# A change to a kernel

A Trainium2 kernel in raw Bass. Each change is traced through the code before it is run; then its result is given, and at the end why.

## The inputs

From the reference program:

~~~python
D_MODEL = 1024
BATCH = 1
SEQ = 128
DEPTH = 2
DEC_BATCH = 1
DEC_SEQ = 512
PAST_LEN = 128
GRID_W = 64
Q_BLOCK = 128
ROPE_THETA = 10000.0
DIFF_HEADS = 4
DIFF_HEAD_DIM = 64
DIFF_V_DIM = 2 * DIFF_HEAD_DIM
DIFF_QK_WIDTH = DIFF_HEADS * 2 * DIFF_HEAD_DIM
DIFF_WIDTH = DIFF_HEADS * DIFF_V_DIM
GQA_HEADS = 8
GQA_KV_HEADS = 2
GQA_HEAD_DIM = 64
GQA_GROUP = GQA_HEADS // GQA_KV_HEADS
GQA_WIDTH = GQA_HEADS * GQA_HEAD_DIM
GQA_KV_WIDTH = GQA_KV_HEADS * GQA_HEAD_DIM
FOURIER_GROUPS = 4
FOURIER_GROUP_DIM = 128
FOURIER_WIDTH = FOURIER_GROUPS * FOURIER_GROUP_DIM
N_BRANCH = 3
BRANCH_WIDTH = 512
IN_SIZES = (DIFF_QK_WIDTH, DIFF_QK_WIDTH, DIFF_WIDTH, GQA_WIDTH, GQA_KV_WIDTH, GQA_KV_WIDTH,
            FOURIER_WIDTH, N_BRANCH * D_MODEL)
IN_COLS = sum(IN_SIZES)
PEER_HEADS = 8
PEER_KEYS = 128
PEER_EXPERTS = PEER_KEYS * PEER_KEYS
PEER_QUERY_DIM = 128
PEER_HALF = PEER_QUERY_DIM // 2
PEER_TOPK = 16
PEER_CHUNK = 128
DEEPNORM_ALPHA = (2 * DEPTH) ** 0.25
def setup_inputs(seed: int = 0) -> dict:
    key = jax.random.key(seed)
    ks = jax.random.split(key, 24)
    def nrm(k, shape, scale):
        return jax.random.normal(k, shape, jnp.float32) * scale
    d = D_MODEL
    return {
        'x_prompt': nrm(ks[0], (BATCH, SEQ, d), 1.0),
        'x_sample': nrm(ks[1], (DEC_BATCH, DEC_SEQ, d), 1.0),
        'cache_diff_k': nrm(ks[2], (DEC_BATCH, DEPTH, PAST_LEN, DIFF_HEADS, 2 * DIFF_HEAD_DIM), 1.0),
        'cache_diff_v': nrm(ks[3], (DEC_BATCH, DEPTH, PAST_LEN, DIFF_HEADS, DIFF_V_DIM), 1.0),
        'cache_gqa_k': nrm(ks[4], (DEC_BATCH, DEPTH, PAST_LEN, GQA_KV_HEADS, GQA_HEAD_DIM), 1.0),
        'cache_gqa_v': nrm(ks[5], (DEC_BATCH, DEPTH, PAST_LEN, GQA_KV_HEADS, GQA_HEAD_DIM), 1.0),
        'c': nrm(ks[6], (DEC_BATCH, d), 1.0),
        'c_ctx': nrm(ks[7], (d,), 1.0),
        'w_mod': nrm(ks[8], (DEPTH, d, 6 * d), 0.5 * d ** -0.5),
        'b_mod': nrm(ks[9], (DEPTH, 6 * d), 0.01),
        'w_in': nrm(ks[10], (DEPTH, d, IN_COLS), d ** -0.5),
        'diff_lam': nrm(ks[11], (DEPTH, 4, DIFF_HEAD_DIM), 0.1),
        'diff_norm_g': 1.0 + nrm(ks[12], (DEPTH, DIFF_V_DIM), 0.01),
        'q_norm_g': 1.0 + nrm(ks[13], (DEPTH, GQA_HEAD_DIM), 0.01),
        'k_norm_g': 1.0 + nrm(ks[14], (DEPTH, GQA_HEAD_DIM), 0.01),
        'w_branch': nrm(ks[15], (DEPTH, N_BRANCH, BRANCH_WIDTH, d), DEEPNORM_BETA * BRANCH_WIDTH ** -0.5),
        'w_out': nrm(ks[16], (DEPTH, d, d), DEEPNORM_BETA * d ** -0.5),
        'ln_g': 1.0 + nrm(ks[17], (DEPTH, 2, d), 0.01),
        'ln_b': nrm(ks[18], (DEPTH, 2, d), 0.01),
        'peer_wq': nrm(ks[19], (DEPTH, d, PEER_HEADS * PEER_QUERY_DIM), d ** -0.5),
        'peer_subkeys': nrm(ks[20], (DEPTH, PEER_HEADS, 2, PEER_KEYS, PEER_HALF), PEER_HALF ** -0.5),
        'peer_u': nrm(ks[21], (DEPTH, PEER_EXPERTS, d), d ** -0.5),
        'peer_v': nrm(ks[22], (DEPTH, PEER_EXPERTS, d), DEEPNORM_BETA),
    }
def setup_inputs(seed=0):
    import zlib
    import numpy as np
    out = dict(_drawn_inputs(seed))
    spreads = {}
    factors = {'cache_diff_k': 7.599,
     'cache_diff_v': 7.265,
     'cache_gqa_k': 8.0,
     'cache_gqa_v': 8.0,
     'b_mod': 3.993,
     'diff_lam': 8.0,
     'diff_norm_g': 8.0,
     'q_norm_g': 8.0,
     'k_norm_g': 5.68}
    for name, (base, spread) in spreads.items():
        noise = np.random.default_rng([zlib.crc32(name.encode()), seed]).standard_normal(out[name].shape)
        drawn = base * np.exp(spread * noise) if base else spread * noise
        out[name] = __import__('jax').numpy.asarray(drawn.astype(out[name].dtype))
    for name, factor in factors.items():
        out[name] = (out[name] * factor).astype(out[name].dtype)
    return out
~~~

## The kernel

This version passes the check below. Parts that the changes do not touch are left out, as marked.

~~~python
from contextlib import ExitStack
from dataclasses import dataclass
import concourse.bass as bass
from concourse import mybir
from concourse.alu_op_type import AluOpType as ALU
F32 = mybir.dt.float32
F32R = mybir.dt.float32r
U32 = mybir.dt.uint32
BF16 = mybir.dt.bfloat16
ACT = mybir.ActivationFunctionType
AX = mybir.AxisListType
P = 128
D = 1024
KC = D // P
LAYERS = 2
NT = 5
T = NT * P
TILES = ((0, 1, 2), (3, 4))
FIRST = (0, 3)
COLS = (3 * P, 2 * P)
# ... lines 21 to 27 left out
RING = 4
SLOT = 2048
# ... lines 30 to 36 left out
MERGE_A, OUT_A = 37, 55
MERGE_B, WQA, MERGE_B2, OUT_B, SUB, WQB, PEER = 59, 62, 66, 81, 85, 86, 90
NB = KEYS // 2
PER_LAYER = PEER + 2 * NB
def merge_slot(group, n):
    if group == 0:
        return MERGE_A + n
    return MERGE_B + n if n < HALF else MERGE_B2 + n - HALF
def out_slot(group, k):
    return (OUT_A, OUT_B)[group] + k
POSITION = [n % RING for n in range(MERGE_A)] \
# ... lines 48 to 50 left out
FILLS = [POSITION.count(p) for p in range(RING + 1)]
# ... lines 52 to 64 left out
PAIR_STEPS = N_UNIT // 2
TILE_PAIRS = UNITS // 2
N_T = 3 * TILE_PAIRS + 6 * (PAIR_STEPS - TILE_PAIRS)
# ... lines 68 to 75 stand in the diff
NS = 2
ND = NT - NS
TD = ND * P
D0 = NS * P
# ... lines 80 to 89 left out
PHASES = 2 * NS
GB = 8
PER_TURN = 16
TURNS = P // PER_TURN
# ... lines 94 to 114 left out
    return 0 if t in TILES[0] else 1
def out_step(group, k):
    return (0, 4 * len(TILES[0]))[group] + len(TILES[group]) * k
# ... lines 118 to 124 stand in the diff
            return ctx.enter_context(nc.semaphore(name))
        slab_floats = 53200
        slab_at = -(-nc.sbuf_base // 32) * 32
# ... lines 128 to 139 left out
        sidx, _ = at("sidx", [NS, P], row_at, U32)
        sgate, _ = at("sgate", [NS, P], row_at + NS * P)
# ... lines 142 to 159 left out
        ring, o = at("ring", [RING, SLOT], o)
        ht_at = o
        hT, o = at("hT", [KC, T], o)
# ... lines 163 to 166 left out
        ring_lo, _ = at("ring_lo", [RING, SLOT], ring_at, F32R)
        hT_lo, _ = at("hT_lo", [KC, T], ht_at, F32R)
# ... lines 169 to 193 left out
        ring_4, _ = at("ring_4", [SLOT], ck_at + SLOT)
        ring_4_lo, _ = at("ring_4_lo", [SLOT], ck_at + SLOT, F32R)
        rot, _ = at("rot", [4, 1024], tmp_at)
        in_hi = [at("in_hi0", [SLOT], f_at, F32R)[0],
                 at("in_hi1", [SLOT], tmp_at + 4224, F32R)[0]]
# ... lines 199 to 203 left out
        mhi = [at("mhi0", [SLOT], z_at + 3 * D, F32R)[0], at("mhi1", [SLOT], ck_at, F32R)[0]]
# ... lines 205 to 252 left out
        qT2_a, _ = at("qT2_a", [8, COLS[0]], k_at)
# ... lines 254 to 274 left out
        set_a = Picked(work_a, pairs_a, whole_a, cand16_a, sif16_a, sv_a, si_a, sif_a, idx_a, pv_a, pi_a, pif_a, pw_a, pm_a)
        set_c = Picked(work_a, pairs_a, whole_a, cand16_a, sif16_a, sv_a, si_a, sif_a, idx, pv_a, pi_a, pif_a, pw_a, pm_a)
        set_b = Picked(work, pairs, whole, cand16, sif16, sv, si, sif, idx, pv, pi, pif, pw, pm)
# ... lines 278 to 291 left out
        hT_hi, o = at("hT_hi", [KC, TD], q2_at, F32R)
# ... lines 293 to 298 left out
        ring_hi[1], o = at("ring_hi1", [SLOT], score_at, F32R)
# ... lines 300 to 324 left out
        slot_full = [sem(f"slot_full{i}") for i in range(RING + 1)]
# ... lines 326 to 374 left out
        h_hi_ready = sem("h_hi_ready")
        h_lo_ready = sem("h_lo_ready")
# ... lines 377 to 382 stand in the diff
        mT_hi_ready = sem("mT_hi_ready")
        mT_lo_ready = sem("mT_lo_ready")
        mg_full = sem("mg_full")
        sg_ready = sem("sg_ready")
        mg_done = sem("mg_done")
        out_full = sem("out_full")
# ... lines 389 to 408 left out
        hhi_ready = sem("hhi_ready")
# ... lines 410 to 430 left out
        def wait_slot(eng, l, n, extra=0):
            p = POSITION[n]
            eng.wait_ge(slot_full[p], 16 * (l * FILLS[p] + POSITION[:n].count(p) + 1 + extra))
# ... lines 434 to 438 left out
        for g in range(2):
            merges = []
            for n in range(6):
                done = 24 * g + 4 * n
                merges += [(mg_full, N_MG, done + 2), (mg_full, N_MG, done + 4), (mg_full, N_MG, done + 4)]
            outs = [(out_full, N_OUT, out_step(g, k + 1)) for k in range(4)]
            if g == 0:
                last_use += merges + outs
            else:
                last_use += merges[:HALF] + [(q_full, N_Q, 4 + k + 1) for k in range(4)] + merges[HALF:] + outs
# ... lines 449 to 461 left out
        def split_slot(group, g):
            return out_slot(group, g - 12) if g >= 12 else merge_slot(group, 3 * (g // 2) + 2 * (g % 2))
        def slot_at(n):
            return ring_4[:, :] if POSITION[n] == RING else ring[:, POSITION[n], :]
        def slot_lo_at(n):
            return ring_4_lo[:, :] if POSITION[n] == RING else ring_lo[:, POSITION[n], :]
        @block.sync
        def _(sp):
            def load(l, n):
# ... lines 471 to 478 stand in the diff
                    elif RING not in POSITION[:n] and POSITION[n] == RING:
                        sp.wait_ge(o_full, layer_at(l, N_UNIT, N_UNIT))
                    else:
# ... lines 482 to 493 stand in the diff
                                 ).then_inc(g_loaded[u], 16)
                sp.wait_ge(g_stored[0], layer_at(l, 16 * ND, 16 * ND))
                sp.wait_ge(g_early, 16 * (l + 1))
                load_g(0, 0)
                load_g(1, 1)
                sp.wait_ge(h_full, layer_at(l, 2 * NB, 2))
                sp.wait_ge(g_stored[1], layer_at(l, 16 * ND, 16 * ND))
                load(l, PEER + RING)
                with sp.Fori(0, NB // 2 - 2) as i:
                    for u in range(4):
                        b2 = u // 2
                        if u % 2 == 0:
                            sp.wait_ge(h_full, l * (2 * NB) + i * 4 + 2 * (b2 + 2))
                        else:
                            sp.wait_ge(v_full, l * NB + i * 2 + (b2 + 1))
                        sp.dma_start(ring[:, (RING + 1 + u) % RING, :],
                                     weights[bass.ds(l * PER_LAYER + i * 4 + (PEER + RING + 1 + u), 1)]
                                     .rearrange("o p f -> (o p) f")
                                     ).then_inc(slot_full[(RING + 1 + u) % RING], 16)
                        if u % 2 == 0:
                            sp.wait_ge(weighed, l * NB + i * 2 + (b2 + 1))
                            load_g(i * 2 + (2 + b2), b2)
                for s in range(2 * NB - 3, 2 * NB):
                    old = s - RING
                    if old % 2:
                        sp.wait_ge(h_full, layer_at(l, 2 * NB, 2 * ((old + 1) // 2 + 1)))
                    else:
                        sp.wait_ge(v_full, layer_at(l, NB, old // 2))
                    load(l, PEER + s)
                    if s < 2 * NB - 1:
                        b = s - (2 * NB - 3) + NB - 2
                        sp.wait_ge(weighed, layer_at(l, NB, b - 1))
                        load_g(b, b % 2)
            sp.wait_ge(layer_done, LAYERS)
            sp.dma_start(y.rearrange("t p d -> p t d"), x[:, :, :]).then_inc(y_stored, 16)
            sp.wait_ge(y_stored, 16)
        @block.gpsimd
        def _(pool):
# ... lines 532 to 534 left out
            for l in range(LAYERS):
# ... lines 536 to 542 left out
                pool.dma_start(one(x_wait).rearrange("o t p d -> p (o t) d"), x[:, :, :]).then_inc(x_away, 16)
                for k in range(N_IN):
                    p = POSITION[IN_SLOT[k]]
# ... lines 546 to 548 left out
                pool.wait_ge(blk_ready, layer_at(l, N_BLK, 2))
                pool.dma_start(one(new_gk).rearrange("o p n -> (o p) n"), zk[:, 0, :]).then_inc(kv_stored, 16)
                pool.wait_ge(z_ready, layer_at(l, N_Z, 5 * 9))
# ... lines 552 to 571 stand in the diff
                    if n == GB // 2:
                        pool.wait_ge(g_stored[1], layer_at(l, 16 * ND, 16 * ND))
                    if n >= GB:
# ... lines 575 to 580 left out
                for phase in range(PHASES):
                    if phase % 2 == 0:
                        pool.wait_ge(sidx_ready, layer_at(l, NS, phase // 2 + 1))
# ... lines 584 to 591 left out
        def _(pe):
# ... lines 593 to 599 left out
            with pe.Fori(0, LAYERS) as l:
                def three(out, a_hi, a_lo, b_hi, b_lo, first, final):
                    mm(out, a_hi, b_hi, start=first, stop=False)
                    mm(out, a_hi, b_lo, start=False, stop=False)
                    return mm(out, a_lo, b_hi, start=False, stop=final)
                def modulation(slot, out):
                    wait_slot(pe, l, slot)
                    w = slot_at(slot).rearrange("p (k n) -> p k n", k=KC)
# ... lines 608 to 623 left out
                def ln_turn(part, src, tiles, first=0):
                    for t in tiles:
                        pe.wait_ge(xn_ready, layer_at(l, 10, 5 * part + t + 1))
                        for h in range(2):
# ... lines 628 to 633 left out
                            for c in range(4):
                                last = turn(bank(ln_bank(part, t, h), c * P, c * P + P),
                                            src[:, t - first, (4 * h + c) * P:(4 * h + c + 1) * P])
# ... lines 637 to 816 left out
                def merge(group, j):
                    pos, half, dc = j // 8, j % 8 // 4, j % 4
                    n = BRANCHES[pos]
                    slot = merge_slot(group, 6 * pos + 3 * half + 1)
                    wb = slot_at(slot).rearrange("p (c n) -> p c n", c=4)
# ... lines 822 to 829 stand in the diff
                        pe.wait_ge(out_done, layer_at(l, N_OUT, out_step(0, 4) - 3 + j))
                    elif group and j < 6:
                        pe.wait_ge(mg_done, layer_at(l, N_MG, 24 + j - 3))
                    elif j >= 2:
                        pe.wait_ge(mg_done, layer_at(l, N_MG, 24 * group + j - 1))
# ... lines 835 to 842 left out
                    group_sum(y_part, wb[:, :, dc * P:dc * P + P], src).then_inc(mg_full, 1)
                def group_sum(out, a, b):
                    return group(out, [(a[:, c, :], b[:, c, :]) for c in range(4)])
                def project_out(grp):
                    pe.wait_ge(mg_done, layer_at(l, N_MG, 24 * grp + 23))
                    tiles = TILES[grp]
                    for k in range(4):
                        pe.wait_ge(olo_ready, layer_at(l, N_OLO, 4 * grp + k + 1))
                        w_hi = mhi[k % 2][:, :].rearrange("p (c n) -> p c n", c=KC)
                        w_lo = slot_lo_at(out_slot(grp, k)).rearrange("p (c n) -> p c n", c=KC)
                        for t in tiles:
                            i = t - tiles[0]
                            j = len(tiles) * k + i
                            if j >= 4:
                                pe.wait_ge(out_done, layer_at(l, N_OUT, out_step(grp, 0) + j - 3))
# ... lines 858 to 863 left out
                            last.then_inc(out_full, 1)
                def score_tile(t):
                    pe.wait_ge(qcur2_ready, l * len(TILES[1]) + t - TILES[1][0] + 1)
                    pe.wait_ge(score_ready, l * NT + t)
                    keys = ring[:, POSITION[SUB], 0:1024].rearrange("p (h n) -> p h n", h=HEADS)
# ... lines 869 to 874 left out
                def score_early(t):
                    if t:
                        pe.wait_ge(score_ready, layer_at(l, NT, t))
                    for h in range(HEADS):
                        for p in range(2):
                            r = slice(64 * p, 64 * p + 64)
                            last = mm(PS[:, 2048 + 1024 * p + h * P:2048 + 1024 * p + h * P + P],
                                      qT2_a[r, h, t * P:t * P + P], keys_a[r, h, :], start=True, stop=True)
                    last.then_inc(sc_full, 1)
                def queries(slot, j0, toks):
                    size = toks.stop - toks.start
                    for k in range(4):
# ... lines 887 to 889 left out
                        w = slot_at(slot + k).rearrange("p (c n) -> p c n", c=KC)
                        b, c0 = query_at(j0 + k, size)
                        for n in range(2):
                            last = group(bank(b, c0 + n * size, c0 + n * size + size),
                                         [(w[:, c, n * P:n * P + P], hT[:, c, toks]) for c in range(KC)])
                        last.then_inc(q_full, 1)
                def tokens_first(t):
                    if t:
                        pe.wait_ge(htok_ready, layer_at(l, 2 * NS, 2 * t))
                    for h in range(2):
                        for c in range(4):
                            last = turn(bank(2 + h, c * P, c * P + P), hT[:, 4 * h + c, t * P:t * P + P])
# ... lines 902 to 912 left out
                for j in range(24):
                    merge(1, j)
                    if j == 3:
# ... lines 916 to 919 left out
                        pe.wait_ge(mg_done, layer_at(l, N_MG, 24 + 4))
# ... lines 921 to 1011 left out
        def _(act):
# ... lines 1013 to 1018 left out
            with act.Fori(0, LAYERS) as l:
# ... lines 1020 to 1042 left out
                def in_slot_hi(k):
                    if k < N_IN:
                        wait_slot(act, l, IN_SLOT[k])
                        nc.scalar.copy(in_hi[k % 2][:, :], ring[:, POSITION[IN_SLOT[k]], :]).then_inc(in_hi_ready, 1)
# ... lines 1047 to 1051 left out
                for t in range(NT):
# ... lines 1053 to 1058 left out
                    nc.scalar.copy(of_tile(h_hi, t), hT[:, :, t * P:t * P + P]).then_inc(h_hi_ready, 1)
                    if t == 2:
                        in_slot_hi(1)
                def project(k):
                    for t in range(NT):
# ... lines 1064 to 1069 left out
                        elif k == 2:
# ... lines 1071 to 1126 left out
                dft_out1(0)
                for k in range(1, 5):
                    dft_out1(k)
# ... lines 1130 to 1138 stand in the diff
                    act.wait_ge(mx_ready, layer_at(l, N_UNIT, g + 1))
                    s0 = 1536 * (g % 2)
                    for m in range(2):
# ... lines 1142 to 1144 left out
                def probs_out(g, m):
# ... lines 1146 to 1149 left out
                    for part in range(1 if t == 0 else 2):
# ... lines 1151 to 1153 left out
                        elif (part == 0) == fifth_first:
# ... lines 1155 to 1161 left out
                for d in range(0, N_UNIT, 2):
# ... lines 1163 to 1165 left out
                    if d == 8:
                        slot_hi(0, 0)
# ... lines 1168 to 1172 left out
                def merged_hi(group, c):
                    act.wait_ge(mg_done, layer_at(l, N_MG, 24 * group + 16 + c + 1))
# ... lines 1175 to 1179 left out
                def sigmoids(group, j):
                    act.wait_ge(mg_full, layer_at(l, N_MG, 24 * group + j + 1))
# ... lines 1182 to 1188 stand in the diff
                def restore(group):
                    for t in TILES[group]:
                        act.dma_start(x_mix[:, t, :], x_wait[bass.ds(l, 1), t].rearrange("o p d -> p (o d)")).then_inc(x_back[t], 16)
                    merged_hi(group, 7)
                    for g in (14, 15):
                        act.wait_ge(out_full, layer_at(l, N_OUT, out_step(group, g - 13)))
                        slot_hi(group, g)
                def queries_out(dst, j):
                    act.wait_ge(q_full, layer_at(l, N_Q, (j | 1 if j < 4 else j) + 1))
                    k = 2 * (j % 4)
                    size = dst.shape[2]
                    b, c0 = query_at(j, size)
                    nc.scalar.copy(dst[:, k:k + 2, :], bank(b, c0, c0 + 2 * size).rearrange("p (h n) -> p h n", h=2)
                                   ).then_inc(q_ready, 1)
                def expand_indices(t, b):
                    act.wait_ge(sif_ready, l * NT + t + 1)
                    nc.scalar.copy(b.sif16[:, :, :, :], b.sif[:, :, :].unsqueeze(3).broadcast_to([P, 16, TOPK, TOPK])
                                   ).then_inc(sif16_ready, 1)
                def exp_best(t, b):
                    act.wait_ge(best_ready, l * NT + t + 1)
                    A(b.pw[:, :, :], b.pv[:, :, :], ACT.Exp).then_inc(exp_ready, 1)
                slot_hi(0, 1)
                for j in range(24):
# ... lines 1212 to 1222 left out
                        rows_out(1)
                    sigmoids(0, j)
# ... lines 1225 to 1236 stand in the diff
                for j in range(24):
                    sigmoids(1, j)
                    if j == 1:
                        modulate(1, (0, 1))
                    if j == 3:
# ... lines 1242 to 1252 stand in the diff
                    if j in (8, 12):
                        t = (j - 8) // 4
                        for h in range(2):
                            act.wait_ge(htok_full, layer_at(l, 2 * NS, 2 * t + h + 1))
                            nc.scalar.copy(hT[:, 4 * h:4 * h + 4, t * P:t * P + P],
                                           bank(2 + h).rearrange("p (c n) -> p c n", c=4)).then_inc(htok_ready, 1)
                    if j == 13:
                        expand_indices(1, set_a)
                    if j == 16:
                        exp_best(1, set_a)
                restore(1)
                root(9, 4, 3)
# ... lines 1265 to 1270 stand in the diff
                def query_tile(t):
                    act.wait_ge(sc_full, l * NT + t)
# ... lines 1273 to 1275 left out
                def split_hi(s, n):
                    act.wait_ge(slot_full[s], 16 * (l * FILLS[s] + n + (POSITION[:PEER].count(s) + 1)))
                    nc.scalar.copy(ring_hi[s][:, :], ring[:, s, :]).then_inc(hi_ready, 1)
# ... lines 1279 to 1293 stand in the diff
                        def gate_quad(i, q):
                            act.wait_ge(oh_ready, l * N_QUAD + t * QUADS + i * 4 + (q + 1))
# ... lines 1296 to 1300 left out
                        def quad_out(i, u):
                            act.wait_ge(quad_full, l * N_QUAD + t * QUADS + i * 4 + (16 * half + u + 1))
                            nc.scalar.copy(st[:, :, bass.ds(i * 16 + 4 * u, 4)],
                                           bank(4 + u).rearrange("p (t j) -> p j t", t=4)).then_inc(quad_ready, 1)
                        if half == 0:
                            gate_quad(0, 0)
                            gate_quad(0, 1)
                        with act.Fori(0, 4 - half) as i:
                            for u in range(4):
                                gate_quad(i, 16 * half + u + 2)
                                quad_out(i, u)
                        if half:
# ... lines 1313 to 1316 left out
                        act.wait_ge(quad_ready, l * N_QUAD + t * QUADS + 16 * (half + 1))
                        parts = ((0, EARLY), (EARLY, NB)) if final and half == 1 else ((0, NB),)
                        for b0, b1 in parts:
                            act.dma_start(
                                gate_matrix.rearrange("b p (g n) -> p b g n", g=2 * ND)[:, b0:b1, bass.ds(t * 2 + half, 1), :]
                                .rearrange("p b g n -> p b (g n)"),
# ... lines 1323 to 1328 stand in the diff
                    expand_tile(t)
                expand_tile(ND - 1, final=True)
# ... lines 1331 to 1342 left out
                def picked_gelu(s):
                    act.wait_ge(picked_ready, layer_at(l, NS, s + 1))
                    A(weight[:, :], picked[:, :], ACT.Gelu).then_inc(picked_act, 1)
                def block_of(i, u):
                    b = i * 2 + u
                    gelu(b)
                    split_hi((3 + 2 * u) % RING, i + (3 + 2 * u) // RING)
                    weight_hi(b, u)
                    split_hi((4 + 2 * u) % RING, i + (4 + 2 * u) // RING)
                act.wait_ge(g_stored[0], layer_at(l, 16 * ND, 16 * ND))
                split_hi(2, 0)
                gelu(0, False)
                split_hi(3, 0)
                weight_hi(0, 0)
                split_hi(0, 1)
                block_of(0, 1)
                for phase in range(PHASES):
                    first, final = phase * TURNS, phase * TURNS + TURNS
                    with act.Fori(max(first, 1), min(final, NB // 2 - 1)) as i:
# ... lines 1362 to 1366 left out
                split_hi(3, NB // 2 - 1)
# ... lines 1368 to 1372 left out
        def _(dve):
# ... lines 1374 to 1385 left out
            with dve.Fori(0, LAYERS) as l:
# ... lines 1387 to 1405 left out
                def h_low(t):
                    ts = slice(t * P, t * P + P)
                    dve.wait_ge(h_hi_ready, layer_at(l, NT, t + 1))
                    tt(hT_lo[:, :, ts], hT[:, :, ts], of_tile(h_hi, t).bitcast(F32), ALU.subtract).then_inc(h_lo_ready, 1)
# ... lines 1410 to 1440 left out
                for t in range(NT):
                    dve.wait_ge(xT_full, layer_at(l, N_XT, 2 * t + 2))
                    for c in range(4):
                        k = 4 + c
                        s = 0 if t == 0 else 1
                        last = ts_(hT[:, k, t * P:t * P + P], bank(4 + (2 * t + 1) % 4, c * P, c * P + P),
# ... lines 1447 to 1498 left out
                mod_add(5)
                dve.wait_ge(kv_stored, 64 * (l + 1))
# ... lines 1501 to 1507 stand in the diff
                    dve.wait_ge(s_full, layer_at(l, N_UNIT, g + 1))
                    s0 = 1536 * (g % 2)
# ... lines 1510 to 1564 left out
                def gated(group, j):
                    size = COLS[group]
                    dve.wait_ge(sg_ready, layer_at(l, N_MG, 24 * group + j + 1))
# ... lines 1568 to 1581 left out
                def mixed_in(group, j):
# ... lines 1583 to 1588 left out
                    dve.wait_ge(out_full, layer_at(l, N_OUT, out_step(group, 0) + j + 1))
# ... lines 1590 to 1600 left out
                def renormed(t, k):
                    inverse_root(k, [t])
                    post_norm(x_mix, lnr, [t])
                    dve.drain()
                    for h in range(2):
                        nc.vector.bn_stats(stats[:, t, h, :], x[:, t, 512 * h:512 * h + 512])
# ... lines 1607 to 1744 left out
                def listed(t):
                    chosen(t, set_a, sgate[:, t, :])
# ... lines 1747 to 1750 left out
                def pick(t, gates, expanded):
                    best_eight(t, set_b, late)
                    dve.wait_ge(tile_expanded, expanded)
                    found_eight(set_b, late, 0)
                    found_eight(set_b, late, 1)
                    next_eight(set_b)
                    found_next(set_b)
                    pair_sums(set_b)
                    pairs_found(set_b)
                    pairs_next(set_b)
                    places(set_b)
                    looked_up(t, set_b)
                    return chosen(t, set_b, gates)
                def hidden(n):
                    t, b = n // 11, set_a
                    step = n % 11
                    if step == 0:
                        best_eight(t, b, early)
                    if step in (1, 2):
                        found_eight(b, early, step - 1)
                    if step == 3:
                        next_eight(b)
                    if step == 4:
                        found_next(b)
                    if step == 5:
                        pair_sums(b)
                    if step == 6:
                        pairs_found(b)
                    if step == 7:
                        pairs_next(b)
                    if step == 8:
                        places(b)
                    if step == 9:
                        looked_up(t, b)
                    if step == 10:
                        listed(t)
# ... lines 1787 to 1797 stand in the diff
                        hidden(16)
                    if j == 14:
                        hidden(17)
                        hidden(18)
                    if 15 <= j < 21:
                        hidden(j + 4)
                merged_lo(1, 6)
# ... lines 1805 to 1811 stand in the diff
                for t in TILES[1]:
                    normalise(t, xn2[:, t - FIRST[1], :]).then_inc(xn_ready, 1)
                for n in range(25, 32):
                    hidden(n)
                chosen(2, set_c, idx[:, 2, :]).then_inc(idx_ready, 1)
# ... lines 1817 to 1833 left out
                with dve.Fori(1, ND) as t:
                    pick(t + NS, idx[:, 2, :], l * ND + t + 1).then_inc(idx_ready, 1)
                    expand(t)
                dve.wait_ge(hhi_ready, l + 1)
                tt(hT_lo[:, :, D0:T], hT[:, :, D0:T], hT_hi[:, :, :].bitcast(F32), ALU.subtract).then_inc(hlo_ready, 1)
# ... lines 1839 to 1841 left out
                sums = [acc[:, 0, :].rearrange("p (c n) -> p c n", c=KC), acc[:, 1, :].rearrange("p (c n) -> p c n", c=KC),
                        spare[:, :].rearrange("p (c n) -> p c n", c=KC), hT[:, :, 0:P]]
# ... lines 1844 to 1853 left out
                def rows_of(phase, turn, c):
# ... lines 1855 to 1859 left out
                    if phase % 2 == 0:
                        hs = hT[:, :, s * P:s * P + P]
# ... lines 1862 to 1865 left out
                def two_blocks(phase, i, final=False):
                    if phase % 2:
                        copy(weight16[:, :], weight[:, bass.ds((i - phase * TURNS) * PER_TURN, PER_TURN)])
                    for u in range(2):
# ... lines 1870 to 1876 left out
                        if not (final and u == 1):
# ... lines 1878 to 1881 left out
                        if not (final and u == 1):
# ... lines 1883 to 1903 left out
                for phase in range(PHASES):
                    first, final = phase * TURNS, phase * TURNS + TURNS
# ... lines 1906 to 1909 left out
                    if phase % 2 == 0:
                        copy(pick16[:, :], pick16[:, :]).then_inc(picked_ready, 1)
                        dve.wait_ge(picked_act, layer_at(l, NS, phase // 2 + 1))
# ... lines 1913 to 1930 left out
                for t in range(NS, NT):
# ... lines 1932 to 1939 left out
def constants(np):
# ... lines 1941 to 1961 left out
    dft = [(g(ang) / np.sqrt(f(4 * P))).astype(np.float32).reshape(4, P, 4 * P).transpose(1, 0, 2).reshape(P, SLOT)
           for g in (np.cos, np.sin)]
    return table, dft
def weight_stream(np, w_mod, w_in, w_branch, w_out, peer_wq, peer_subkeys, peer_u, peer_v, dft):
    out = np.zeros((LAYERS, PER_LAYER, P, SLOT), np.float32)
    def columns(w, c0, width=256):
        return w[:, c0:c0 + width].reshape(-1, P, width).transpose(1, 0, 2).reshape(P, -1)
    for l in range(LAYERS):
# ... lines 1970 to 1976 left out
        for group in range(2):
            for pos, n in enumerate((2, 0, 1)):
                for half in range(2):
                    m = 6 * pos + 3 * half
# ... lines 1981 to 1983 left out
                    s[merge_slot(group, m + 1)] = columns(branch, 512 * half, 512)
                    for g in range(2):
                        s[merge_slot(group, m + 2 * g)] = columns(w_in[l], 2816 + n * D + 512 * half + 256 * g)
            for k in range(4):
                s[out_slot(group, k)] = columns(w_out[l], 256 * k)
        for k in range(4):
            s[WQA + k] = s[WQB + k] = columns(peer_wq[l], 256 * k)
        s[SUB, :, 0:1024] = peer_subkeys[l].transpose(1, 3, 0, 2).reshape(P, 1024)
        u = peer_u[l].reshape(P, NB, 2, KC, P).transpose(1, 4, 3, 2, 0).reshape(NB, P, SLOT)
        v = peer_v[l].reshape(P, NB, 2, D).transpose(1, 0, 2, 3).reshape(NB, P, SLOT)
# ... lines 1994 to 1997 left out
    return out.reshape(LAYERS * PER_LAYER, P, SLOT)
def build(nc):
    def dram(name, shape, kind):
        return nc.dram_tensor(name, shape, F32, kind=kind).ap()
    ins = {n: dram(n, s, "ExternalInput") for n, s in (
        ("weights", (LAYERS * PER_LAYER, P, SLOT)), ("u_rows", (LAYERS * EXPERTS, D)),
# ... lines 2004 to 2006 left out
    outs = {n: dram(n, s, "ExternalOutput") for n, s in (
        ("y", (NT, P, D)), ("new_dk", (LAYERS, P, 512)), ("new_dv", (LAYERS, P, 512)),
# ... lines 2009 to 2015 stand in the diff
    rows = np.concatenate([i["diff_lam"].reshape(LAYERS, 256), i["q_norm_g"], i["k_norm_g"], i["diff_norm_g"]], 1)
    b = i["b_mod"]
# ... lines 2018 to 2033 left out
def kernel(**inputs):
# ... lines 2035 to 2042 left out
    return (y[0:1], y[1:].reshape(1, 512, D),
            r["new_dk"].reshape(1, LAYERS, P, 4, P), r["new_dv"].reshape(1, LAYERS, P, 4, P),
            r["new_gk"].reshape(1, LAYERS, P, 2, 64), r["new_gv"].reshape(1, LAYERS, P, 2, 64))
~~~

## The check

Each version is built for the chip and then run in the instruction-level simulator with its race detector on. The run must end, and the outputs must be finite and agree with the reference within bounds. A version can fail by a data race, a semaphore race, a deadlock, NaN or inf, wrong values, a read of memory that it has not written, or a refusal by the build. The simulator fills memory that was never written with NaN and refuses most reads of bytes that still belong to an earlier tile.

## Change 1, to the kernel above

~~~diff
--- before.py
+++ after.py
@@ -68,8 +68,8 @@
 N_BR = NT
 N_MG = 48
 N_OUT = 20
-N_MHI = 32
-N_MLO = 24
+N_SPLITS = 12
+N_MHI = 20
 N_OLO = 8
 N_MT = 2 * KC
 N_Q = 12
@@ -118,7 +118,7 @@
 def layer_at(l, per_layer, n):
     return l * per_layer + n
 def trunk(nc, weights, u_rows, v_rows, consts, x_in, cond, bcol, rows, lnrows, cache_k, cache_v, x_wait,
-          y, new_dk, new_dv, new_gk, new_gv, gate_matrix):
+          y, new_dk, new_dv, new_gk, new_gv, gate_matrix, gate_splits):
     ctx = ExitStack()
     with ctx:
         def sem(name):
@@ -377,6 +377,9 @@
         in_hi_ready = sem("in_hi_ready")
         in_lo_ready = sem("in_lo_ready")
         mhi_ready = sem("mhi_ready")
+        mhi_full = [sem(f"mhi_full{i}") for i in range(2)]
+        hi_stored = sem("hi_stored")
+        lo_stored = sem("lo_stored")
         mlo_ready = sem("mlo_ready")
         olo_ready = sem("olo_ready")
         keys_full = sem("keys_full")
@@ -471,8 +474,25 @@
                 sp.dma_start(slot_at(n),
                              weights[bass.ds(l * PER_LAYER + n, 1)].rearrange("o p f -> (o p) f")
                              ).then_inc(slot_full[POSITION[n]], 16)
+            def store_lo(l, g):
+                sp.wait_ge(mlo_ready, layer_at(l, N_SPLITS, g + 1))
+                sp.dma_start(gate_splits[2 * g + 1], slot_at(split_slot(0, g))).then_inc(lo_stored, 16)
+            def load_hi(l, g):
+                if g < 2:
+                    sp.wait_ge(out_full, layer_at(l, N_OUT, out_step(0, g + 3)))
+                else:
+                    sp.wait_ge(mg_full, layer_at(l, N_MG, 24 + 2 * (g - 1)))
+                sp.wait_ge(hi_stored, layer_at(l, 16 * N_SPLITS, 16 * N_SPLITS))
+                sp.dma_start(mhi[g % 2][:, :].bitcast(F32), gate_splits[2 * g]).then_inc(mhi_full[g % 2], 16)
+            def load_lo(l, g):
+                n = split_slot(1, g)
+                sp.wait_ge(lo_stored, layer_at(l, 16 * N_SPLITS, 16 * N_SPLITS))
+                sp.dma_start(slot_at(n), gate_splits[2 * g + 1]).then_inc(slot_full[POSITION[n]], 16)
+            split_of = [{split_slot(group, g): g for g in range(N_SPLITS)} for group in range(2)]
             with sp.Fori(0, LAYERS) as l:
                 for n in range(PEER + RING):
+                    if n - 4 in split_of[0]:
+                        store_lo(l, split_of[0][n - 4])
                     if n < RING:
                         if n in (0, RING - 1):
                             sp.wait_ge(ring_free, l * 2 + (1 if n == 0 else 2))
@@ -482,12 +502,28 @@
                         before = max(k for k in range(n) if POSITION[k] == POSITION[n])
                         s, per, value = last_use[before]
                         sp.wait_ge(s, layer_at(l, per, value))
+                        if before in split_of[0]:
+                            sp.wait_ge(lo_stored, layer_at(l, 16 * N_SPLITS, 16 * (split_of[0][before] + 1)))
                     if n == WQA:
                         sp.wait_ge(out_full, layer_at(l, N_OUT, out_step(0, 4)))
                         sp.dma_start(keys_a[:, :, :].rearrange("p h n -> p (h n)"),
                                      weights[bass.ds(l * PER_LAYER + SUB, 1), :, 0:HEADS * P].rearrange("o p f -> (o p) f")
                                      ).then_inc(keys_full, 16)
-                    load(l, n)
+                    for half in range(6):
+                        if n == merge_slot(1, 3 * half + 1):
+                            if half:
+                                load_hi(l, 2 * half)
+                        if n == merge_slot(1, 3 * half + 2):
+                            if half == 0:
+                                load_hi(l, 0)
+                            else:
+                                load_hi(l, 2 * half + 1)
+                    if n == WQA:
+                        load_hi(l, 1)
+                    if n in split_of[1]:
+                        load_lo(l, split_of[1][n])
+                    else:
+                        load(l, n)
                 def load_g(b, u):
                     sp.dma_start(G[:, u, :, :, :].rearrange("p g j t -> p (g j t)"),
                                  gate_matrix[bass.ds(b, 1)].rearrange("o p n -> (o p) n")
@@ -552,20 +588,18 @@
                 pool.dma_start(one(new_dk).rearrange("o p n -> (o p) n"), z[:, 0, 0, :]).then_inc(kv_stored, 16)
                 pool.dma_start(one(new_dv).rearrange("o p n -> (o p) n"), V[:, 0, 0:512]).then_inc(kv_stored, 16)
                 pool.dma_start(one(new_gv).rearrange("o p n -> (o p) n"), V[:, 0, 512:640]).then_inc(kv_stored, 16)
-                def slot_lo(group, g):
-                    n = split_slot(group, g)
-                    pool.wait_ge(mhi_ready, layer_at(l, N_MHI, 16 * group + g + 1))
+                def slot_lo(g):
+                    n = split_slot(0, g)
+                    pool.wait_ge(mhi_ready, layer_at(l, N_MHI, g + 1))
                     nc.gpsimd.tensor_tensor(slot_lo_at(n), slot_at(n), mhi[g % 2][:, :].bitcast(F32),
                                             ALU.subtract).then_inc(mlo_ready, 1)
                 for g in range(10):
-                    slot_lo(0, g)
+                    slot_lo(g)
                 pool.wait_ge(row_full, layer_at(l, 2, 2))
                 pool.dma_start(lnr[:, :, :], lnrows[l * 2:l * 2 + 1].rearrange("o a n -> (o a n)")
                                .partition_broadcast(P)).then_inc(ln1_rows, 16)
                 for g in range(10, 12):
-                    slot_lo(0, g)
-                for g in range(12):
-                    slot_lo(1, g)
+                    slot_lo(g)
                 pool.wait_ge(g_stored[0], layer_at(l, 16 * ND, 16 * ND))
                 def gather(phase, k):
                     n = phase * P + k
@@ -822,8 +856,11 @@
                     g = j // 2
                     size = COLS[group]
                     ts = slice(FIRST[group] * P, FIRST[group] * P + size)
-                    if j % 2 == 0:
-                        pe.wait_ge(mlo_ready, layer_at(l, N_MLO, 12 * group + g + 1))
+                    if j % 2 == 0 and group == 0:
+                        pe.wait_ge(mlo_ready, layer_at(l, N_SPLITS, g + 1))
+                    elif j % 2 == 0:
+                        wait_slot(pe, l, split_slot(1, g))
+                        pe.wait_ge(mhi_full[g % 2], layer_at(l, 8 * N_SPLITS, 16 * (g // 2 + 1)))
                     wg_hi = mhi[g % 2][:, :].rearrange("p (c n) -> p c n", c=KC)
                     wg_lo = slot_lo_at(split_slot(group, g)).rearrange("p (c n) -> p c n", c=KC)
                     if group and j < 4:
@@ -1130,9 +1167,14 @@
                     dft_out2(k - 1)
                 dft_out2(4)
                 def slot_hi(group, g):
-                    n = split_slot(group, g)
+                    n = out_slot(group, g - 12) if g >= 12 else split_slot(group, g)
                     wait_slot(act, l, n)
+                    if group == 0 and 2 <= g < 14:
+                        act.wait_ge(hi_stored, layer_at(l, 16 * N_SPLITS, 16 * (g - 1)))
                     nc.scalar.copy(mhi[g % 2][:, :], slot_at(n)).then_inc(mhi_ready, 1)
+                    if g < 12:
+                        act.wait_ge(mhi_ready, layer_at(l, N_MHI, g + 1))
+                        act.dma_start(gate_splits[2 * g], mhi[g % 2][:, :].bitcast(F32)).then_inc(hi_stored, 16)
                 def exps(g):
                     t, u = unit(g)
                     w = P if t == 0 else 640
@@ -1182,7 +1224,7 @@
                     if j >= 2:
                         act.wait_ge(mg_done, layer_at(l, N_MG, 24 * group + j - 1))
                     A(sg[:, j % 2, 0:COLS[group]], merge_banks(group, j)[1], ACT.Sigmoid).then_inc(sg_ready, 1)
-                    if j % 2 and (group == 0 or j >= 4):
+                    if j % 2 and (group == 0 or j >= 21):
                         slot_hi(group, j // 2 + 2)
                     if j >= 17:
                         merged_hi(group, j - 17)
@@ -1225,12 +1267,8 @@
                     if j == 1:
                         root(2, 20)
                 restore(0)
-                act.wait_ge(out_full, layer_at(l, N_OUT, out_step(0, 3)))
-                slot_hi(1, 0)
                 for t in TILES[0]:
                     root(3 + t, t + 1, t)
-                act.wait_ge(out_full, layer_at(l, N_OUT, out_step(0, 4)))
-                slot_hi(1, 1)
                 for t in TILES[0]:
                     root(6 + t, t + 1, t)
                 act.wait_ge(mod_ready, layer_at(l, 2, 2))
@@ -1242,11 +1280,8 @@
                         for q in range(4):
                             queries_out(qT2_a[:, :, 0:P], q)
                         modulate(1, [2])
-                        for q in range(4, 7):
+                        for q in range(4, 8):
                             queries_out(qT2_a[:, :, P:3 * P], q)
-                        slot_hi(1, 2)
-                        queries_out(qT2_a[:, :, P:3 * P], 7)
-                        slot_hi(1, 3)
                         expand_indices(0, set_a)
                     if j == 5:
                         exp_best(0, set_a)
@@ -1265,6 +1300,7 @@
                 root(10, 5, 4)
                 root(11, NT, 3)
                 modulate(1, TILES[1])
+                expand_indices(2, set_a)
                 for q in range(8, 12):
                     queries_out(qT2, q)
                 act.drain()
@@ -1279,15 +1315,17 @@
                 def expand_tile(t, first=False, final=False):
                     if not final:
                         query_tile(t + (NS + 1))
-                    expand_indices(t + NS, set_c if first else set_b)
-                    exp_best(t + NS, set_c if first else set_b)
+                    else:
+                        nc.scalar.copy(hT_hi[:, :, :], hT[:, :, D0:T]).then_inc(hhi_ready, 1)
+                        split_hi(0, 0)
+                    if first:
+                        exp_best(NS, set_c)
+                    else:
+                        expand_indices(t + NS, set_b)
+                        exp_best(t + NS, set_b)
                     act.wait_ge(idxT_full, l * ND + t + 1)
                     nc.scalar.copy(idxT[:, :, :].rearrange("p a n -> p (a n)"), bank(4, 0, 3 * P)).then_inc(idxT_ready, 1)
                     for half in range(2):
-                        if final and half == 1:
-                            nc.scalar.copy(hT_hi[:, :, :], hT[:, :, D0:T]).then_inc(hhi_ready, 1)
-                            split_hi(0, 0)
-                            split_hi(1, 0)
                         if not first:
                             act.wait_ge(g_stored[half], 16 * (l * ND + t))
                         st = stg[:, half, :, :, :].rearrange("p b j t -> p (b j) t")
@@ -1323,6 +1361,8 @@
                                 stg[:, half, b0:b1, :, :].rearrange("p b j t -> p b (j t)")
                                 ).then_inc(g_early if b1 == EARLY else g_stored[half], 16)
                     nc.scalar.copy(used, const[:, 0:1]).then_inc(tile_expanded, 1)
+                    if final:
+                        split_hi(1, 0)
                 wait_slot(act, l, SUB)
                 expand_tile(0, first=True)
                 with act.Fori(1, ND - 1) as t:
@@ -1501,7 +1541,7 @@
                 dve.wait_ge(f2_full, layer_at(l, N_F, N_F))
                 def out_lo(group, k):
                     n = out_slot(group, k)
-                    dve.wait_ge(mhi_ready, layer_at(l, N_MHI, 16 * group + 12 + k + 1))
+                    dve.wait_ge(mhi_ready, layer_at(l, N_MHI, (12, 16)[group] + k + 1))
                     tt(slot_lo_at(n), slot_at(n), mhi[k % 2][:, :].bitcast(F32), ALU.subtract).then_inc(olo_ready, 1)
                 def maxima(g):
                     w = P if unit(g)[0] == 0 else 640
@@ -1787,11 +1827,9 @@
                 for j in range(24):
                     gated(1, j)
                     if j == 3:
-                        for n in range(6):
+                        dve.wait_ge(lo_stored, layer_at(l, 16 * N_SPLITS, 16 * N_SPLITS))
+                        for n in range(8):
                             hidden(n)
-                    if j == 4:
-                        hidden(6)
-                        hidden(7)
                     if 5 <= j < 13:
                         hidden(j + 3)
                     if j == 13:
@@ -1805,7 +1843,8 @@
                 merged_lo(1, 7)
                 for j in range(8):
                     mixed_in(1, j)
-                renormed(3, 9)
+                    if j == 6:
+                        renormed(3, 9)
                 renormed(4, 10)
                 aggregate(TILES[1])
                 inverse_root(11, TILES[1])
@@ -2009,7 +2048,8 @@
         ("new_gk", (LAYERS, P, P)), ("new_gv", (LAYERS, P, P)))}
     gate_matrix = dram("gate_matrix", (NB, P, 2 * TD), "Internal")
     x_wait = dram("x_wait", (LAYERS, NT, P, D), "Internal")
-    trunk(nc, **ins, **outs, gate_matrix=gate_matrix, x_wait=x_wait)
+    gate_splits = dram("gate_splits", (2 * N_SPLITS, P, SLOT), "Internal")
+    trunk(nc, **ins, **outs, gate_matrix=gate_matrix, x_wait=x_wait, gate_splits=gate_splits)
 def layouts(np, i):
     c = np.ascontiguousarray
     table, dft = constants(np)
~~~

### Trace

1. The hunks, in order.
   - Constants: `N_SPLITS = 12`, `N_MHI = 20`; `N_MLO` goes.
   - Signature: a DRAM operand `gate_splits`.
   - Semaphores: `mhi_full[0..1]`, `hi_stored`, `lo_stored`.
   - Sync queue: `store_lo`, `load_hi`, `load_lo`, and `split_of`; `mhi` and ring slots are filled from `gate_splits`.
   - Sync loop: a `lo_stored` wait before reuse, placements of `load_hi`, `load_lo` in place of `load`.
   - Pool: `slot_lo` for group 0 only.
   - PE `merge`: group 1 waits on `slot_full` and `mhi_full`.
   - ACT `slot_hi`: a wait on `hi_stored`, a wait on `mhi_ready`, a DMA to `gate_splits[2 * g]`.
   - ACT `sigmoids`: group 1 splits only from `j >= 21`; `slot_hi(1, 0..3)` removed; query copies regrouped.
   - ACT: `expand_indices(2, set_a)` is earlier; `hT_hi`, `split_hi(0, 0)` and `split_hi(1, 0)` move.
   - DVE: the `out_lo` count, `hidden(6)` and `hidden(7)` at j = 3 behind `lo_stored`, `renormed(3, 9)` at j = 6.
   - `build`: the internal tensor `gate_splits` of 24 rows.

2. `mhi_ready` counts. Group 0 runs g = 0..15: two at the start, `j // 2 + 2` for odd j (2..13), then 14 and 15 in `restore`. That is 16. Group 1 runs j = 21 and 23 (g = 12, 13), then 14 and 15: 4. The total 20 equals `N_MHI`. `out_lo` with `(12, 16)[group] + k + 1` asks 13..16 and 17..20. This closes.

3. `mlo_ready` counts. Pool makes 10 + 2 = 12 per layer, and both `store_lo` and PE use `layer_at(l, N_SPLITS, g + 1)`. This closes.

4. `mhi_full` counts. Each parity gets 6 loads of 16, so 96 per layer, and `8 * N_SPLITS` is 96. For g = 0 the wait is 16, for g = 6 it is 64, for g = 11 it is 96. The load of g + 2 waits `mg_full >= 24 + 2 * (g + 1)`, which PE reaches after its own wait for load g. Only one load per parity is therefore in flight. This closes.

5. Does `load_hi` overwrite `mhi` still in use? For g = 0 it waits `out_full` at `out_step(0, 3)`, after the products with k = 2 from `mhi[0]`; g = 1 waits `out_step(0, 4)`. For g = 2 it waits 24 + 2, after merges j = 0 and 1. For g = 11 it waits 24 + 20, after j = 18, 19 of g = 9. At j = 21 ACT copies g = 12 into `mhi[0]`, having waited for `mg_full` 24 + 22, the end of g = 10. This closes.

6. Does the DMA in `slot_hi` read finished data? `act.wait_ge(mhi_ready, layer_at(l, N_MHI, g + 1))` precedes it, on ACT's own increment of the copy. `load_hi` waits for all 12 stores, 192. That wait asks for the whole sum issued, so it is sound.

7. Is the overwrite of `mhi[g % 2]` by the copy of g ordered behind the store of g - 2? The line is `act.wait_ge(hi_stored, layer_at(l, 16 * N_SPLITS, 16 * (g - 1)))`. In layer 0:
   - g = 0: no wait; copy into `mhi[0]`; store 0 issued, +16.
   - g = 1: no wait, because g < 2; copy into `mhi[1]`; store 1 issued, +16.
   - g = 2: wait `hi_stored >= 16`, with 32 issued; then `mhi[0]` is overwritten.

8. Can store 1 supply some of the 16 that g = 2 waits for? Both stores increment the one semaphore `hi_stored`. ACT does not wait for store 0 before issuing store 1: in `slot_hi(0, 1)` only `wait_slot`, the copy and the `mhi_ready` wait come before it, which concern the copy. The Trainium skill's page "DMA: Bandwidth & Descriptors" says that up to 16 SDMA engines each add 1 when their share lands, and that a shared semaphore with two DMAs in flight can pass its threshold before the earlier one has landed. With ten engines done for store 0 and six for store 1 the value is 16 while store 0 still reads `mhi[0]`. Use of the same ACT queue does not help, as that page states that completion is not FIFO per issuing engine.

9. Does any other wait order store 0 before that point? Pool's `slot_lo` waits `mhi_ready` only. PE's group 0 merge waits `mlo_ready`. The `mg_full` wait in `sigmoids` follows PE. None of these follows a DMA store. The Sync wait on the full 192 comes only for group 1. At g = 3 the wait is 32 with 48 issued, and at g = 7 it is 96 with 112 issued: the same overlap. At g = 13 the wait is 192 with 192 issued, which is sound. The suspicion stands for g = 2..12.

10. The second shared semaphore, `lo_stored`. `store_lo` is issued at n with `n - 4` a split slot. The reuse wait asks `16 * (split_of[0][before] + 1)`. If `before` is n - 4, the wait covers all stores issued. If the fifth position makes `before` n - 5, then adjacent split slots 39 and 40 give stores g = 1 and g = 2 both issued before the wait for 32, the same defect. The lines that build `POSITION` past `MERGE_A` are left out, so this is not decided.

11. `load_lo`. It waits 192 on `lo_stored`, all 12 issued, then fills the slot and increments `slot_full`; `wait_slot(pe, l, split_slot(1, g))` awaits it. The number of fills per position does not change. The DMA copies fp32 bytes between SBUF and DRAM, and both shapes are `[P, SLOT]`. It closes.

12. `expand_indices(2, set_a)` earlier on ACT waits `sif_ready` 3. DVE reaches `pair_sums` of tile 2 at n = 27, after `normalise` of both tiles, which ACT has fed with its roots. Nothing there waits for the query copies. No cycle appears.

13. `hT_hi` is now copied at the start of the last tile. It starts at `q2_at`. The lines that give its neighbours and those that copy the last query tile are left out, so an overlap cannot be settled. `split_hi(1, 0)` comes after the last tile's own waits.

14. Weighing: no count leads to a certain deadlock and no value is changed by design. The first fault met is in layer 0 at `slot_hi(0, 2)`: a partial wait on `hi_stored` which store 0 and store 1 can both meet. The code path is present on every schedule. The data race on `mhi[0]` that follows is a consequence of that wait. The forecast is a semaphore race on `hi_stored`, with a pass only if the detector treats same-queue stores as ordered.

Verdict before the run: it fails with a semaphore race (chance of passing: 22 in 100).

### Result

The version read memory that it had not written, or went out of bounds.

~~~text
RuntimeError: Attempt to read data for sbuf tensor ring_68 (id: 26) accessed memory that's potentially conflicting with
  - ring_lo_72 (line 134, 
~~~

## Trying a fix

The message, cut after "line 134,", says that a read through `ring_68` met bytes held by `ring_lo_72`. Pool's `slot_lo` subtracts into `slot_lo_at(n)`, the `ring_lo` view. After `mlo_ready`, the new `store_lo` reads those bytes through `slot_at(...)`, the `ring` view. The `load_lo` line has the mirrored slip: it fills through `slot_at(n)` what PE's `merge` reads through `slot_lo_at`. Both need the view that the other side uses, bitcast to F32 so that the DMA casts nothing. Step 8's fault is also mended: before the copy of g, g stores stand issued, at most 12, so that count must be awaited. Step 10's `lo_stored` wait likely has the same gap, if slots there rotate over five; counting slots up to `n - 4` asks for every store issued.

~~~diff
--- before.py
+++ after.py
@@ -477,5 +477,5 @@
             def store_lo(l, g):
                 sp.wait_ge(mlo_ready, layer_at(l, N_SPLITS, g + 1))
-                sp.dma_start(gate_splits[2 * g + 1], slot_at(split_slot(0, g))).then_inc(lo_stored, 16)
+                sp.dma_start(gate_splits[2 * g + 1], slot_lo_at(split_slot(0, g)).bitcast(F32)).then_inc(lo_stored, 16)
             def load_hi(l, g):
                 if g < 2:
@@ -488,5 +488,5 @@
                 n = split_slot(1, g)
                 sp.wait_ge(lo_stored, layer_at(l, 16 * N_SPLITS, 16 * N_SPLITS))
-                sp.dma_start(slot_at(n), gate_splits[2 * g + 1]).then_inc(slot_full[POSITION[n]], 16)
+                sp.dma_start(slot_lo_at(n).bitcast(F32), gate_splits[2 * g + 1]).then_inc(slot_full[POSITION[n]], 16)
             split_of = [{split_slot(group, g): g for g in range(N_SPLITS)} for group in range(2)]
             with sp.Fori(0, LAYERS) as l:
@@ -504,5 +504,5 @@
                         sp.wait_ge(s, layer_at(l, per, value))
                         if before in split_of[0]:
-                            sp.wait_ge(lo_stored, layer_at(l, 16 * N_SPLITS, 16 * (split_of[0][before] + 1)))
+                            sp.wait_ge(lo_stored, layer_at(l, 16 * N_SPLITS, 16 * sum(k <= n - 4 for k in split_of[0])))
                     if n == WQA:
                         sp.wait_ge(out_full, layer_at(l, N_OUT, out_step(0, 4)))
@@ -1171,5 +1171,5 @@
                     wait_slot(act, l, n)
                     if group == 0 and 2 <= g < 14:
-                        act.wait_ge(hi_stored, layer_at(l, 16 * N_SPLITS, 16 * (g - 1)))
+                        act.wait_ge(hi_stored, layer_at(l, 16 * N_SPLITS, 16 * min(g, N_SPLITS)))
                     nc.scalar.copy(mhi[g % 2][:, :], slot_at(n)).then_inc(mhi_ready, 1)
                     if g < 12:
~~~

Store and refill now use the view that Pool writes and PE reads, so the refused read goes. Each wait on `hi_stored` or `lo_stored` asks for all that stands issued: g = 2 asks 32, g = 12 and 13 ask 192. The larger waits need only DMAs already issued, so no deadlock appears. The risk left is a fault that the first message hid, chiefly the moved `hT_hi` copy or the early `expand_indices`, whose neighbours are left out. A pass is somewhat likelier than not. Chance of passing: 62 in 100.

The patched version passed the check.

The run confirms that nothing else in the check stands in the way. It tested the four lines together, so neither wait is proven alone, and the patched version was not run on a chip. The two view edits move the same bytes as before, so for the reported fault they only satisfy the check and change nothing that a chip would do. The `hi_stored` wait removes a real gap but adds order: for g = 2 to 12 the copy of g now also awaits store g - 1, which reads the other buffer. The `lo_stored` line rests on left-out positions.

## Why change 1 failed

The rule comes from the simulator: for most reads, bytes written under one tensor name may not be read under another that overlaps them. Before the change the low halves were both written and read as `slot_lo_at`, and `slot_at` was read only after a load had written it. By the code a chip would move the same bytes either way, since addresses and width are equal and the `mlo_ready` wait already orders the DMA after Pool's write. That the refused reader is `store_lo` is likely; the message does not name the instruction.

The trace in hindsight. Step 11 went wrong. It said of `load_lo` that both shapes are `[P, SLOT]` and that it closes; it checked shape and count, and did not ask under which name the bytes would be read. No step examined the source operand of `store_lo`; step 3 took only its count. Pool's destination, `slot_lo_at(n)`, set beside that operand shows the crossing before any run. The same diff got it right for `mhi`, where `mhi[g % 2][:, :].bitcast(F32)` keeps one name.

Steps 7 to 9 name a second defect, the shared `hi_stored`, which by the Trainium skill's "DMA: Bandwidth & Descriptors" can release a wait too early on a chip. The run did not report it; it stopped at the name fault, so no run shows whether the simulator would have refused that wait. Step 14 was therefore wrong to forecast a semaphore race as the first fault met. The patched version asks there for every store issued. One semaphore for each parity would also have served, with the copy of g waiting for store g - 2 and not for store g - 1. Step 10 rightly left `lo_stored` undecided, as it rests on left-out lines.

To carry over. When a change adds a DMA that saves or restores a buffer declared under two names for the same bytes, check that each read uses the name of the last write, on the save side and on the restore side, because this simulator refuses most reads that cross the names. Matching shapes and semaphore counts do not show this.
